# A change to a kernel

A Trainium2 kernel in raw Bass. Each change is traced through the code before it is run; then its result is given, and at the end why.

## The inputs

From the reference program:

~~~python
D_MODEL = 1024
BATCH = 1
SEQ = 256
DEPTH = 1
MEM_TOKENS = 256
EPS = 1e-6
MLA_HEADS = 8
MLA_NOPE = 64
MLA_ROPE = 32
MLA_V = 64
MLA_Q_RANK = 256
MLA_KV_RANK = 128
ROPE_BASE = 10000.0
Q_BLOCK = 128
HY_WIDTH = D_MODEL - MLA_HEADS * MLA_V
HY_ORDER = 2
HY_DIRS = 2
HY_BANDS = 16
HY_EMB = 1 + 2 * HY_BANDS
HY_FFN = 64
HY_TARGET = 1e-2
HY_FAST_PCT = 0.3
HY_SLOW_PCT = 1.5
OFF_Q = 0
OFF_KV = OFF_Q + MLA_Q_RANK
OFF_KR = OFF_KV + MLA_KV_RANK
OFF_HY = OFF_KR + MLA_ROPE
IN_COLS = OFF_HY + 3 * HY_WIDTH
MEM_HEADS = 4
MEM_HEAD_DIM = D_MODEL // MEM_HEADS
N_GROUPS = 4
EXPERTS_PER_GROUP = 8
TOP_K_IN_GROUP = 2
D_EXPERT = 256
D_MIX = D_MODEL
D_LRU = D_MIX // 2
D_ATTN = D_MIX - D_LRU
N_LRU_BLOCKS = 8
LRU_BLOCK = D_LRU // N_LRU_BLOCKS
CONV_WIDTH = 4
LRU_C = 8.0
N_HEADS = 8
HEAD_DIM = D_ATTN // N_HEADS
MOBA_BLOCK = 256
MOBA_TOPK = 3
Q_CHUNK = 32
REL_BUCKETS = 32
REL_MAX_DIST = 128
N_EXPERTS = N_GROUPS * EXPERTS_PER_GROUP
EXPERT_TOPK = 2
MOE_ROWS = 128
N_MOD = 6
def setup_inputs(seed=0):
    out = dict(first_inputs(seed))
    for name, value in second_inputs(seed + 1).items():
        if name != "x":
            out[name + "_2"] = value
    return out
def setup_inputs(seed=0):
    import zlib
    import numpy as np
    out = dict(_drawn_inputs(seed))
    spreads = {}
    factors = {'q_norm_g': 2.975,
     'hy_freq': 5.737,
     'attn_out_g': 3.166,
     'hy_out_g': 2.954,
     'cross_norm_g': 8.0,
     'mem_norm_g': 5.685,
     'ffn_norm_g': 3.702,
     'b_route_group': 7.656,
     'b_route_expert': 4.25,
     'final_norm_g': 20.798,
     'b_ada_2': 3.617,
     'conv_b_2': 8.0,
     'w_gate_a_2': 3.259,
     'b_gate_a_2': 64.0,
     'b_gate_x_2': 23.312,
     'rel_bias_2': 2.814,
     'norm_lru_g_2': 94.589,
     'norm_attn_g_2': 79.118,
     'ln1_b_2': 2.69,
     'b_router_group_2': 38.42,
     'b_router_expert_2': 60.756,
     'ln2_b_2': 2.76}
    for name, (base, spread) in spreads.items():
        noise = np.random.default_rng([zlib.crc32(name.encode()), seed]).standard_normal(out[name].shape)
        drawn = base * np.exp(spread * noise) if base else spread * noise
        out[name] = __import__('jax').numpy.asarray(drawn.astype(out[name].dtype))
    for name, factor in factors.items():
        out[name] = (out[name] * factor).astype(out[name].dtype)
    return out
~~~

## The kernel

This version passes the check below. Parts that the changes do not touch are left out, as marked.

~~~python
from contextlib import ExitStack
import concourse.bass as bass
import numpy as np
from concourse import mybir
F32 = mybir.dt.float32
F32R = mybir.dt.float32r
I32 = mybir.dt.int32
ALU = mybir.AluOpType
ACT = mybir.ActivationFunctionType
AXX = mybir.AxisListType.X
P = 128
S = 256
D = 1024
KD = D // P
TT = S // P
# ... lines 16 to 18 left out
HW = 512
ORDER = 2
EMB, FFN = 33, 64
XH, XHD = 4, 256
G, EPG = 4, 8
# ... lines 24 to 31 left out
EPS1, EPS2 = 1e-6, 1e-5
# ... lines 33 to 59 left out
def _tables():
# ... lines 61 to 85 left out
    scale = (NOPE + ROPE) ** -0.5
# ... lines 87 to 89 left out
    th = 2 * np.pi * tt * ff / (2 * S)
# ... lines 91 to 117 left out
UNITS = [("filt", 2048 + 2048 + 512 + 256 + 256 + 64 + 64), ("lat", KD * LAT), ("hy0", KD * HW), ("hy1", KD * HW), ("hy2", KD * HW),
# ... lines 119 to 123 left out
UNITS2 = [(n, 4096) for n in ("win0", "ada10", "ada11", "win2", "win3", "win1", "win4", "wp0", "wp1")]
# ... lines 125 to 129 left out
STAGES = [("f1", 1), ("f2", 1), ("f3_0", 4), ("hT", 4), ("sp0", 5), ("f3_1", 4), ("lat", 2), ("sp1", 5),
          ("hy0", 2), ("hy1", 2), ("hyT0", 2), ("latT", 2), ("hy2", 2), ("hyT1", 2),
          ("uq", 4), ("uk", 4), ("uv", 2), ("hyT2", 2), ("zs0", 4)]
STAGES += [("sc0", 1), ("sc1", 1)]
for _h in range(H1):
    STAGES += ([(f"ada{_h}", 1)] if _h < 6 else []) + [(f"pT{_h}", 1)] \
        + ([(f"adac{_h}", 1)] if _h < 6 else []) + ([(f"sc{_h + 2}", 1)] if _h + 2 < H1 else []) + [(f"pv{_h}", 1)]
    if _h == 2:
        STAGES += [("cv0", 2)]
    if _h == 5:
        STAGES += [("zs1", 4)]
STAGES += [("cv1", 2), ("memT", 4), ("mk", 4), ("mv", 4), ("mixT", 4), ("wo", 4), ("cT", 4), ("mq", 4),
           ("xs0", 1), ("xs1", 1)]
for _h in range(XH):
    STAGES += ([(f"ada{6 + _h}", 1)] if _h < 2 else []) + [(f"xT{_h}", 1)] \
        + ([(f"adac{6 + _h}", 1)] if _h < 2 else []) + ([(f"xs{_h + 2}", 1)] if _h + 2 < XH else []) + [(f"xv{_h}", 1)]
STAGES += [("mo", 4)]
def _moe_stages(b):
    ada = [[(f"ada{i}", 1), (f"adac{i}", 1)] if b == 1 else [] for i in (8, 9)]
    return [(f"rT{b}", 4), (f"rt{b}", 1)] + ada[0] + [(f"cnt{b}", 1)] + ada[1] + [("bias", 1)] * (b == 1) + [(f"gx{b}", 8), (f"swT{b}", 2)] \
# ... lines 150 to 162 stand in the diff
    for _j in range(_w):
        _b = _at[0][_j] if _at else (_n + _j) % 8
        PLACE_AT[_name, _j] = (_b, _used[_b])
        _used[_b] += 1
    _n += 0 if _at else _w
LAST = {"filt": ("sp1", 4), "lat": ("lat", 1), "hy0": ("hy0", 1), "hy1": ("hy1", 1), "hy2": ("hy2", 1), "mla": ("uv", 1)}
for _s, _st in (("mk", "mk"), ("mv", "mv"), ("wo", "wo"), ("mq", "mq"), ("mo", "mo")):
    LAST.update({f"{_s}0": (_st, 1), f"{_s}1": (_st, 3)})
LAST.update({f"ada{_i}": (f"adac{_i}", 0) for _i in range(12)})
LAST.update({f"win{_i}": (_st, 1) for _i, _st in enumerate(("xl", "yl", "aq", "ak", "av"))})
LAST.update({"wp0": ("wpb1", 0), "wp1": ("wpb1", 1)})
# ... lines 174 to 181 stand in the diff
MOMENTS = [(0, 0), (0, 1), (1, 0), (1, 1), (2, 1), (3, 0), (3, 1)]
DEVS = [(0, 0), (0, 1), "f", "a", (1, 0), (2, 0), (1, 1), (2, 1)]
NORMS = [(_t, 2) for _t in ("xn_x", "ao_n", "xn_m", "z_n", "xn_c", "xn_r1", "xn_u", "xn_r2")]
# ... lines 185 to 191 left out
def two_blocks(nc, A, out):
    ctx = ExitStack()
    with ctx:
# ... lines 195 to 197 left out
        def sem(name):
            if name not in made:
                made[name] = ctx.enter_context(nc.semaphore(name))
            return made[name]
        tab = sb("tab", [P, NTAB])
        col = sb("col", [P, NCOL])
        X = sb("X", [P, TT, D])
# ... lines 205 to 207 left out
        wr = sb("wr", [P, 2, KD * (G + NE)])
        keep = sb("keep", [P, 2 * (G + NE) + NE])
# ... lines 210 to 213 left out
        with ExitStack() as again:
# ... lines 215 to 217 left out
            HTf = twice("HT", [P, KD * S])
# ... lines 219 to 224 left out
        def three(ap, a):
            return ap.rearrange("p (a b) -> p a b", a=a)
        HT = three(HTf[:, :], KD)
# ... lines 228 to 230 left out
        def C(name, k=0, w=1, rows=P):
            return col[0:rows, COL_AT[name] + k:COL_AT[name] + k + w]
        ident, ones, stack = T("ident"), T("ones"), T("stack")
# ... lines 234 to 268 left out
        low_x, low_m = three(XNf[:, :], KD), three(area(12288, 2048), KD)
# ... lines 270 to 291 left out
        xc, rg, ig, aa, th, hh, gy, sq = [three(area(3072 + 1024 * i, 1024), 4) for i in range(8)]
        diag1 = three(area(10240, 1024), KD)
# ... lines 294 to 297 left out
        g1row = area(16256, 1024)
        aoT, loT, ao_low, lo_low = rg, ig, xc, aa
# ... lines 300 to 302 left out
        def take(pe, stage, j=0):
            b, use = place(stage, j)
            assert use == taken[b], (stage, j, taken)
            taken[b] += 1
            if use:
                pe.wait_ge(sem(f"bank_free{b}"), use)
            return bank[b]
        def full(last, stage, j=0):
            last.then_inc(sem(f"bank_full{place(stage, j)[0]}"), 1)
        def got(eng, stage, j=0):
            b, use = place(stage, j)
            eng.wait_ge(sem(f"bank_full{b}"), use + 1)
            return bank[b]
        def free(last, stage, j=0):
            last.then_inc(sem(f"bank_free{place(stage, j)[0]}"), 1)
        def ready(eng, stage, j=0):
            b, use = place(stage, j)
            eng.wait_ge(sem(f"bank_free{b}"), use + 1)
# ... lines 321 to 342 left out
        def R(ap):
            return bass.AP(rounded[ap.tensor.name], ap.offset, ap.ap)
# ... lines 345 to 351 left out
        def high(act, name, chunks):
            arrived(act, name)
            for c in chunks:
                if c >= 2:
                    if name in ("wp0", "wp1") and c == 3:
                        got(act, f"wpa{name[2]}", 1)
                    else:
                        act.wait_ge(sem("w_used"), 2 * SPLIT.index(name) + c - 1 - (name == "wp1"))
                w, h = part_at(name, c)
                nc.scalar.activation(R(h), w, ACT.Copy).then_inc(sem("w_high"), 1)
        def low(dve, name, chunks):
            for c in chunks:
                dve.wait_ge(sem("w_high"), chunks_to(name, c))
                w, h = part_at(name, c)
                nc.vector.tensor_tensor(R(w), w, R(h), ALU.subtract).then_inc(sem("w_low"), 1)
# ... lines 367 to 381 left out
        ssq_a, rstd_a, dev_a, eps_a, eps_2, idle = [stat(n) for n in (4, 4, 2, 2, 1, 1)]
# ... lines 383 to 388 left out
        gmx, gex, gsum, pgrp = route(2), three(route(8), TT), route(2), route(2)
        ohg, cand4, i1g = three(route(8), TT), three(route(8), TT), route(2)
        ein, ein2, cand8 = three(route(16), TT), three(route(16), TT), three(route(16), TT)
        spread = route(64).rearrange("p (t g e) -> p t g e", t=TT, g=G)
        m1, m2, i1, i2, ex2, w1, w2 = [route(2) for _ in range(7)]
# ... lines 394 to 454 left out
        def _(pe):
            mm, tr = nc.tensor.matmul, nc.tensor.transpose
# ... lines 457 to 465 left out
            def banks_of(stage):
                return [(stage, j) for j in range(4)]
# ... lines 468 to 495 left out
            def channel_out(stage, units, x, x_low, src):
                for u, name in enumerate(units):
                    ps = [take(pe, stage, 2 * u + i) for i in range(2)]
                    for c in range(CHUNKS):
                        channel_chunk(stage, u, name, c, ps, x, x_low, src)
            def channel_chunk(stage, u, name, c, ps, x, x_low, src):
                ready(pe, *src[c])
                pe.wait_ge(sem("w_low"), chunks_to(name, c))
                wl, wh = part_at(name, c)
                for a in range(2):
                    k = 2 * c + a
                    for i in range(4):
                        o = slice(i * P, (i + 1) * P)
                        last = three_pass(ps[i // 2][:, (i % 2) * S:(i % 2 + 1) * S],
                                          ((wh[:, a, o], wl[:, a, o]), (x[:, k, :], x_low[:, k, :])),
                                          k == 0 and i % 2 == 0, k == KD - 1 and i % 2 == 1)
                        if k == KD - 1 and i % 2:
                            full(last, stage, 2 * u + i // 2)
                if c < 2:
                    last.then_inc(sem("w_used"), 1)
# ... lines 516 to 712 left out
            def moe(b):
# ... lines 714 to 852 left out
                def pairs_T(stage, js):
                    for j in js:
# ... lines 855 to 858 left out
                        full(last, stage, j % 4)
                def scatter(pt):
# ... lines 861 to 863 left out
                    for t in range(TT):
                        for half in range(2):
                            tok, cols = slice(t * P, (t + 1) * P), slice(half * 512, (half + 1) * 512)
                            mm(acc[2 * t + half][:, :], R(swT[:, pt, tok]), R(ytok[:, pt, cols]), start=b == 2 and pt == 0,
                               stop=False)
                            last = mm(acc[2 * t + half][:, :], R(swT[:, pt, tok]), R(ytok_low[:, pt, cols]),
                                      start=False, stop=pt == NPAIR // P - 1)
                            if pt == NPAIR // P - 1:
                                full(last, f"sct{b}", 2 * t + half)
# ... lines 873 to 879 left out
            def gate_row(stage, dg, ready_sem):
                pe.wait_ge(sem(ready_sem), 1)
                for j in range(2):
                    ps = take(pe, stage, j)
                    full(mm(ps[:, :], ones, dg[:, 4 * j:4 * j + 4, :].rearrange("p a b -> p (a b)"),
                            start=True, stop=True), stage, j)
# ... lines 886 to 888 left out
            transposed("uT", XN, KD, "xn_u")
            channel_out("xl", ["win0"], HT, low_x, banks_of("uT"))
            ada_col(10)
            ada_col(11)
            channel_out("aq", ["win2"], HT, low_x, banks_of("uT"))
            pe.wait_ge(sem("gates_w"), 16)
            for j in range(2):
                ready(pe, "xl", j)
            for stage, o in (("ga", 0), ("gx", 4 * P)):
                for j in range(2):
                    ps = take(pe, stage, j)
                    for a in range(2):
                        i = 2 * j + a
                        last = mm(ps[:, a * S:(a + 1) * S], ROW[:, o + i * P:o + (i + 1) * P], xc[:, i, :],
# ... lines 903 to 908 stand in the diff
                mm(ps[:, 0:P], Q2[g:g + 64, i, 0:P], K2[g:g + 64, i, 0:P], start=True, stop=True)
                full(mm(ps[:, P:P + S], Q2[g:g + 64, i, P:S], K2[g:g + 64, i, :], start=True, stop=True), f"as{h}")
            def first_scores(c):
                if c == 1:
                    all_ready("aq", 2)
# ... lines 914 to 922 stand in the diff
                    wp_ps[u] = [take(pe, f"wpa{u}", t) for t in range(TT)]
                pe.wait_ge(sem("w_low"), chunks_to(f"wp{u}", c))
                wl, wh = part_at(f"wp{u}", c)
                for a in range(2):
                    i = 2 * c + a
                    for t in range(TT):
                        tok = slice(t * P, (t + 1) * P)
                        last = three_pass(wp_ps[u][t][:, :], ((loT[:, i, tok], lo_low[:, i, tok]), (wh[:, a, :], wl[:, a, :])),
                                          i == 0, i == 3)
                        if i == 3:
                            full(last, f"wpa{u}", t)
                if c == 0:
                    last.then_inc(sem("w_used"), 1)
            def wp_attention(t, u):
                ps = take(pe, f"wpb{t}", u)
                tok = slice(t * P, (t + 1) * P)
                for c in (2, 3):
                    pe.wait_ge(sem("w_low"), chunks_to(f"wp{u}", c))
                    wl, wh = part_at(f"wp{u}", c)
                    for a in range(2):
                        i = 2 * (c - 2) + a
                        ready(pe, f"ap{i}")
# ... lines 945 to 973 stand in the diff
                for c in range(3):
                    last = tr(ps[:, c * P:(c + 1) * P], prob2[:, h % 2, c * P:(c + 1) * P], ident)
                full(last, f"aT{h}")
# ... lines 977 to 982 left out
                if h % 2 == 0:
                    ap = take(pe, f"ap{h // 2}")
                g = slice(64 * (h % 2), 64 * (h % 2) + 64)
                hc = slice(h * 64, (h + 1) * 64)
                mm(ap[g, 0:S], V2[:, 0, hc], probT2[:, h % 2, 0:S], start=True, stop=False)
                last = mm(ap[g, P:S], V2[:, 1, hc], probT2[:, h % 2, S:S + P], start=False, stop=True)
                if h % 2:
                    full(last, f"ap{h // 2}")
                else:
# ... lines 992 to 999 stand in the diff
            moe(2)
        @block.scalar
        def _(act):
            A_ = nc.scalar.activation
            steps = [0]
            def link(ins):
                steps[0] += 1
                ins.then_inc(sem("act_step"), 1)
                act.wait_ge(sem("act_step"), steps[0])
            squared = [0]
            def square(junk_, src, total):
                if squared[0]:
                    act.wait_ge(sem("squares"), squared[0])
                squared[0] += 1
                A_(junk_, src, ACT.Square, accum_out=total).then_inc(sem("squares"), 1)
# ... lines 1015 to 1018 left out
            def channel_evac(stage, dst, n, scale, bias=None, even=0):
                for j in range(even, n, 2):
                    ps = got(act, stage, j)
                    for a in range(2):
                        k = 2 * j + a
                        src = ps[:, a * S:(a + 1) * S]
                        if scale is None:
                            last = A_(dst[:, k, :], src, ACT.Copy)
                        elif bias is None:
                            last = A_(dst[:, k, :], src, ACT.Copy, scale=scale(k))
                        else:
                            last = A_(dst[:, k, :], src, ACT.Identity, scale=scale(k), bias=bias(k))
                    free(last, stage, j)
            act.wait_ge(sem("tab"), 32)
            A_(mod[:, 0:8], C("c_2", 0, 8), ACT.Silu).then_inc(sem("silu_c"), 1)
            lam = C("lru_lambda_2", 0, 4)
            spa, spy = sp_l[:, 0:4], sp_l[:, 4:8]
            link(A_(spa, lam, ACT.Abs))
            A_(spy, spa, ACT.Exp, scale=-1.0).then_inc(sem("lam_exp"), 1)
# ... lines 1038 to 1045 left out
            def hyena_conv(third):
                if third:
                    got(act, f"hyT{third - 1}", 1)
                for j in range(2):
                    ps = got(act, f"hy{third}", j)
                    for a in range(2):
                        i = 4 * third + 2 * j + a
                        A_(conv_t[:, 2 * j + a, :], ps[:, a * S:(a + 1) * S], ACT.Identity,
                           scale=C("hy_conv_w", 12 + i), bias=C("hy_conv_b", i)).then_inc(sem("mid_tap"), 1)
# ... lines 1055 to 1076 left out
            def copies(stage, dsts):
                for j, dst in enumerate(dsts):
                    ps = got(act, stage, j)
                    free(A_(dst, ps[:, :], ACT.Copy), stage, j)
# ... lines 1081 to 1159 left out
            high_evac("cT", HT, 4, lambda k: C("cross_norm_g", k))
# ... lines 1161 to 1165 left out
            A_(QX[:, 4, :], ps[:, 0:S], ACT.Copy)
            free(A_(QX[:, 5, :], ps[:, S:2 * S], ACT.Copy), "mq", 2)
            def x_out(h):
                ps = got(act, f"xv{h}")
                A_(R(oT[:, 2 * h:2 * h + 2, :]), three(ps[:, :], 2), ACT.Copy).then_inc(sem("x_high"), 1)
            for h in range(XH):
# ... lines 1172 to 1175 left out
                for t in range(TT):
                    last = A_(prob[:, h % 2, t, :], ps[:, t * S:(t + 1) * S], ACT.Exp, bias=xmax[:, h, t:t + 1],
                              scale=float(XHD ** -0.5), accum_out=xsum[:, h, t:t + 1])
# ... lines 1179 to 1183 left out
                if h >= 1:
# ... lines 1185 to 1187 left out
                    free(A_(probT[:, (h - 1) % 2, :, :], three(ps[:, :], TT), ACT.Copy), f"xT{h - 1}")
            ps = got(act, f"xT{XH - 1}")
            got(act, f"xv{XH - 3}")
            free(A_(probT[:, (XH - 1) % 2, :, :], three(ps[:, :], TT), ACT.Copy), f"xT{XH - 1}")
# ... lines 1192 to 1196 left out
            def moe(b):
                if b == 1:
                    squares("r", lambda t: X[:, t, :], lambda t: XN[:, t, :], ssq_r,
                            lambda t: (ready(act, "mo", t), ready(act, "mo", 2 + t)))
                    gain, shift = (lambda k: C("ffn_norm_g", k)), None
                else:
                    gain, shift = (lambda k: mod[:, 32 + k:33 + k]), (lambda k: mod[:, 24 + k:25 + k])
# ... lines 1204 to 1215 stand in the diff
                    free(A_(brow[0:H1, :], ps[0:H1, :], ACT.Copy), "bias")
                    ready(act, "bias")
                    act.dma_start(bias_rows, brow[0:H1, :]).then_inc(sem("bias_out"), 16)
                for k in range(0, KD, 2):
                    ps = got(act, f"gx{b}", k)
                    if shift is None:
                        last = A_(xsT[:, k, 0:NPAIR], ps[:, :], ACT.Copy, scale=gain(k))
                    else:
                        last = A_(xsT[:, k, 0:NPAIR], ps[:, :], ACT.Identity, scale=gain(k), bias=shift(k))
                    free(last, f"gx{b}", k)
                for j in range(2):
                    ps = got(act, f"swT{b}", j)
                    for a in range(2):
                        last = A_(spare[:, 2 * j + a, :], ps[:, a * S:(a + 1) * S], ACT.Copy,
                                  accum_out=pair_w[:, 2 * j + a:2 * j + a + 1])
                    last.then_inc(sem("x_high"), 1)
                if b == 2:
                    copies("g2r", [g2row[:, 0:512], g2row[:, 512:1024]])
                gu_bank, guT_bank, d_bank, dT_bank = expert_banks(b)
                def silu(e):
                    act.wait_ge(sem(f"gsum{b}"), e + 1)
                    A_(sg, gu_sum[:, 0:2 * WIN], ACT.Silu).then_inc(sem(f"silu{b}"), 1)
                def evac_gu(e, first=False):
# ... lines 1239 to 1241 left out
                    A_(gu_sb, gu_bank[:, :], ACT.Copy).then_inc(sem(f"gu_sb{b}"), 1)
                def evac_down(e, first=False):
# ... lines 1244 to 1246 left out
                    A_(d_sb[:, 0:512], d_bank[0][:, :], ACT.Copy).then_inc(sem(f"d_lo{b}"), 1)
# ... lines 1248 to 1262 left out
                with act.If(n > 0):
                    with act.Fori(0, n) as j:
                        act.wait_ge(sem(f"extra_gu{b}"), j + 1)
                        A_(gu_sb, gu_bank[:, :], ACT.Copy).then_inc(sem(f"extra_gs{b}"), 1)
# ... lines 1267 to 1269 left out
                        A_(d_sb[:, 0:512], d_bank[0][:, :], ACT.Copy).then_inc(sem(f"extra_d{b}"), 1)
                if b == 1:
                    link(A_(dev_f, ones[:, 0:TT], ACT.Sqrt))
                for j in range(8):
                    ps = got(act, (f"yTa{b}", f"yTb{b}")[j // 4], j % 4)
                    A_(R(ytok[:, j // 2, (j % 2) * 512:(j % 2 + 1) * 512]), ps[:, :], ACT.Copy,
                       scale=pair_w[:, j // 2:j // 2 + 1]).then_inc(sem("x_high"), 1)
# ... lines 1277 to 1290 left out
            A_(dev_f, eps_f, ACT.Sqrt, scale=float(1 / (EPS2 * ALPHA ** 2))).then_inc(sem("dev"), 1)
# ... lines 1292 to 1296 left out
            for j in range(4):
                ps = got(act, "uT", j)
                for a in range(2):
                    k = 2 * j + a
                    src = ps[:, a * S:(a + 1) * S]
                    A_(low_x[:, k, :], src, ACT.Identity, scale=mod[:, 8 + k:9 + k], bias=mod[:, k:k + 1])
                    last = A_(R(HT[:, k, :]), src, ACT.Identity, scale=mod[:, 8 + k:9 + k], bias=mod[:, k:k + 1])
# ... lines 1304 to 1308 left out
            for j in range(2):
                ps = got(act, "xl", j)
                for a in range(2):
                    i = 2 * j + a
                    A_(xc[:, i, :], ps[:, a * S:(a + 1) * S], ACT.Identity, scale=C("conv_w_2", 12 + i),
                       bias=C("conv_b_2", i)).then_inc(sem("last_tap"), 1)
            high(act, "win2", (2, 3))
            high(act, "win3", (0, 1))
            for stage, dst, bias in (("ga", rg, "b_gate_a_2"), ("gx", ig, "b_gate_x_2")):
                for j in range(2):
                    ps = got(act, stage, j)
                    for a in range(2):
                        i = 2 * j + a
                        last = A_(dst[:, i, :], ps[:, a * S:(a + 1) * S], ACT.Sigmoid, bias=C(bias, i))
                    free(last, stage, j)
            high(act, "win3", (2,))
            act.wait_ge(sem("lam"), 1)
            ready(act, "ga", 1)
# ... lines 1327 to 1339 stand in the diff
                    got(act, f"aT{h - 2}")
                A_(prob2[:, h % 2, 0:P], score[:, 0:P], ACT.Exp, bias=amax[:, h, 0:1],
                   accum_out=asum[:, h, 0:1]).then_inc(sem("a_prob"), 1)
                A_(prob2[:, h % 2, P:P + S], score[:, P:P + S], ACT.Exp, bias=amax[:, h, 1:2],
                   accum_out=asum[:, h, 1:2]).then_inc(sem("a_prob"), 1)
            def attention_out(i):
                ps = got(act, f"ap{i}")
                if i == 0:
# ... lines 1348 to 1386 stand in the diff
            A_(dev_a, eps_a, ACT.Sqrt).then_inc(sem("dev"), 1)
            def deviation_of(i, t):
                act.wait_ge(sem("moments"), MOMENTS.index((i, t)) + 1)
                A_(dev_n[i][:, t:t + 1], mv_[i][:, t, 1:2], ACT.Sqrt, bias=eps_2).then_inc(sem("dev"), 1)
            junk2 = area(14336, 1024)
            deviation_of(1, 0)
            act.wait_ge(sem("x_mid"), 1)
            link(A_(junk2, X[:, 0, :], ACT.Copy, accum_out=sum_z))
            link(A_(mean_z, sum_z, ACT.Copy, scale=-1.0 / D))
            link(A_(junk2, X[:, 0, :], ACT.Square, bias=mean_z, accum_out=ssq_z))
            A_(dev_n[2][:, 0:1], ssq_z, ACT.Sqrt, scale=1.0 / D, bias=eps_2).then_inc(sem("dev"), 1)
            deviation_of(1, 1)
            deviation_of(2, 1)
            link(A_(idle, eps_2, ACT.Exp))
            moe(2)
        @block.vector
        def _(dve):
            V = nc.vector
            steps = [0]
            def link(ins):
                steps[0] += 1
                ins.then_inc(sem("dve_step"), 1)
                dve.wait_ge(sem("dve_step"), steps[0])
# ... lines 1410 to 1425 left out
            def channel_evac(stage, dst, n, scale, bias=None, even=1):
                for j in range(even, n, 2):
                    ps = got(dve, stage, j)
                    for a in range(2):
                        k = 2 * j + a
                        src = ps[:, a * S:(a + 1) * S]
                        if scale is None:
# ... lines 1433 to 1475 left out
            V.tensor_copy(cm[:, :, 0:1], mod[:, 0:8].unsqueeze(2)).then_inc(sem("cm"), 1)
# ... lines 1477 to 1520 left out
            def filter_parts(n):
                for t in range(TT):
# ... lines 1523 to 1537 left out
                    V.tensor_tensor(odd[:, t, :], filt_f, filt_b, ALU.subtract).then_inc(sem("parts"), 1)
# ... lines 1539 to 1564 left out
            V.tensor_copy(KT[64:128, :, :], latTb[64:128, 3:4, :].broadcast_to([64, H1, S])).then_inc(sem("k_rope"), 1)
# ... lines 1566 to 1655 left out
            def x_out(h):
# ... lines 1657 to 1659 left out
                free(V.tensor_tensor(R(low_m[:, 2 * h:2 * h + 2, :]), three(ps[:, :], 2), R(oT[:, 2 * h:2 * h + 2, :]),
                                     ALU.subtract), f"xv{h}")
            x_max(0)
            x_max(1)
            for h in range(XH):
                ready(dve, f"xs{h}")
                link(V.reciprocal(xinv[:, h, :], xsum[:, h, :]))
# ... lines 1667 to 1679 left out
            def first_hit(hit, values, cand, best, n):
                link(V.tensor_tensor(hit, values, best.unsqueeze(2).broadcast_to([P, TT, n]), ALU.is_equal))
                idx = T("g99" if n == G else "e99").unsqueeze(1).broadcast_to([P, TT, n])
                link(V.tensor_tensor(cand, hit, idx, ALU.mult))
                link(V.tensor_reduce(out=i1g, in_=cand, axis=AXX, op=ALU.min))
                link(V.tensor_tensor(hit, idx, i1g.unsqueeze(2).broadcast_to([P, TT, n]), ALU.is_equal))
            def moe(b):
                if b == 1:
                    normalised("r", lambda t: X[:, t, :], lambda t: XN[:, t, :], rstd_r, "xn_r1")
                    gain, shift = (lambda k: C("ffn_norm_g", k)), None
                else:
                    gain, shift = (lambda k: mod[:, 32 + k:33 + k]), (lambda k: mod[:, 24 + k:25 + k])
                channel_evac(f"rT{b}", HT, 4, gain, shift)
                for t in range(TT):
                    dve.wait_ge(sem("xn_high"), TT * (b - 1) + t + 1)
                    V.tensor_tensor(R(xn_low[:, t, :]), XN[:, t, :], R(xn_high[:, t, :]), ALU.subtract
                                    ).then_inc(sem("xn_low"), 1)
                ps = got(dve, f"rt{b}")
                dve.wait_ge(sem("bias_r"), 32)
                dve.wait_ge(sem("zeros"), 3)
                lg = three(ps[:, 0:128], TT)[:, :, 0:G + NE]
                free(V.tensor_tensor(L, lg, biasr[b - 1].unsqueeze(1).broadcast_to([P, TT, G + NE]), ALU.add), f"rt{b}")
# ... lines 1702 to 1712 stand in the diff
                link(V.reduce_sum(ein, spread.rearrange("p t g e -> p t e g"), AXX))
                link(V.reduce_max(m1, ein, AXX))
                first_hit(oh1, ein, cand8, m1, EPG)
# ... lines 1716 to 1730 stand in the diff
                link(V.tensor_tensor(w2, w1, ex2, ALU.mult))
                ps = got(dve, f"cnt{b}")
                link(V.tensor_copy(counts, ps[:, 2 * NE:3 * NE]))
                link(V.tensor_tensor_scan(incl, counts, zero32, 0.0, ALU.add, ALU.add))
                link(V.tensor_tensor(starts, incl, counts, ALU.subtract))
                free(V.tensor_tensor(posm, three(ps[:, 0:2 * NE], TT), starts.unsqueeze(1).broadcast_to([P, TT, NE]),
                                     ALU.add), f"cnt{b}")
                ready(dve, f"cnt{b}")
                for m, pos in ((M1, pos1), (M2, pos2)):
                    link(V.tensor_tensor(m, m, posm, ALU.mult))
                    link(V.reduce_sum(pos, m, AXX))
                iota = T("iota")
                for t in range(TT):
                    link(V.tensor_scalar(R(sel[:, t, :]), iota, pos1[:, t:t + 1], None, ALU.is_equal))
                    V.scalar_tensor_tensor(out=R(sel[:, t, :]), in0=iota, scalar=pos2[:, t:t + 1], in1=R(sel[:, t, :]),
# ... lines 1746 to 1757 left out
                if b == 2:
                    V.tensor_tensor(diag2, ident.unsqueeze(1).broadcast_to([P, KD, P]),
                                    mod[:, 40:48].unsqueeze(2).broadcast_to([P, KD, P]), ALU.mult).then_inc(sem("diag2"), 1)
                for k in range(1, KD, 2):
                    ps = got(dve, f"gx{b}", k)
# ... lines 1763 to 1766 left out
                    free(last, f"gx{b}", k)
                for j in range(2):
# ... lines 1769 to 1772 left out
                    free(V.tensor_scalar(R(swT[:, sw, :]), three(ps[:, :], 2), 0.0, None, ALU.is_gt), f"swT{b}", j)
# ... lines 1774 to 1801 left out
                def hidden(e, first=False):
                    dve.wait_ge(sem(f"guT_done{b}"), e + 1)
                    gate_sum().then_inc(sem(f"gsum{b}"), 1)
# ... lines 1805 to 1907 left out
            def block2_start(t):
                dve.wait_ge(sem("dev"), t + 1)
                link(V.reciprocal(rstd_n[0][:, t:t + 1], dev_u[:, t:t + 1]))
                V.tensor_scalar(XN[:, t, :], X[:, t, :], mv_[0][:, t, 0:1], rstd_n[0][:, t:t + 1],
                                ALU.subtract, ALU.mult).then_inc(sem("normed"), 1)
# ... lines 1913 to 1923 left out
            idb = ident.unsqueeze(1).broadcast_to([P, KD, P])
            for j in range(4):
                x_highs[0] += 1
                dve.wait_ge(sem("x_high"), x_highs[0])
                for k in (2 * j, 2 * j + 1):
                    last = V.tensor_tensor(R(low_x[:, k, :]), low_x[:, k, :], R(HT[:, k, :]), ALU.subtract)
                free(last, "uT", j)
                if j == 0:
                    low(dve, "win0", (1,))
            V.tensor_tensor(diag1, idb, mod[:, 16:24].unsqueeze(2).broadcast_to([P, KD, P]), ALU.mult
                            ).then_inc(sem("diag1"), 1)
            dve.wait_ge(sem("dev"), TT + 1)
            V.reciprocal(scale_f, dev_f)
            low(dve, "win0", (2, 3))
            low(dve, "win2", (0, 1))
            for j in range(2):
                ps = got(dve, "xl", j)
                for a in range(2):
# ... lines 1942 to 1944 left out
                    for back in (1, 2, 3):
                        last = V.scalar_tensor_tensor(out=c[:, back:S], in0=u[:, 0:S - back],
                                                      scalar=C("conv_w_2", 4 * (3 - back) + i), in1=c[:, back:S],
# ... lines 1948 to 1950 left out
                        elif a == 0:
                            link(last)
                free(last, "xl", j)
                low(dve, "win2", (2 + j,))
            modulation(10)
            modulation(11)
            low(dve, "win3", (0, 1))
# ... lines 1958 to 1979 stand in the diff
                return bass.AP(ap.tensor, ap.offset + step * (n - 1), [*ap.ap[:-1], [-step, n]])
            def a_max(h):
                ps = got(dve, f"as{h}")
# ... lines 1983 to 1987 left out
                V.tensor_reduce(out=amax[:, h, 0:1], in_=score[:, 0:P], axis=AXX, op=ALU.max, negate=True)
                V.tensor_reduce(out=amax[:, h, 1:2], in_=score[:, P:P + S], axis=AXX, op=ALU.max, negate=True
                                ).then_inc(sem("a_max"), 1)
            def a_norm(h):
                dve.wait_ge(sem("a_prob"), TT * (h + 1))
                link(V.reciprocal(ainv[:, h, :], asum[:, h, :]))
# ... lines 1994 to 1996 left out
            def attention_low(i):
# ... lines 1998 to 2000 left out
                free(V.scalar_tensor_tensor(out=R(ao_low[:, i, :]), in0=ps[:, 0:S], scalar=C("norm_attn_g_2", i),
                                            in1=R(aoT[:, i, :]), op0=ALU.mult, op1=ALU.subtract), f"ap{i}")
            mix = [gy[:, 2 * t:2 * t + 2, :].rearrange("p a b -> p (a b)") for t in range(TT)]
            def wp_lru(u):
                cols = slice(u * 512, (u + 1) * 512)
                for t in range(TT):
                    ps = got(dve, f"wpa{u}", t)
                    link(V.scalar_tensor_tensor(out=mix[t], in0=ps[:, :], scalar=rstd_a[:, 2 + t:3 + t],
                                                in1=g1row[:, cols], op0=ALU.mult, op1=ALU.mult))
                    x = X[:, t, cols]
                    free(V.scalar_tensor_tensor(out=x, in0=x, scalar=scale_f[:, t:t + 1], in1=mix[t], op0=ALU.mult, op1=ALU.add),
                         f"wpa{u}", t)
                for t in range(TT):
                    ready(dve, f"wpa{u}", t)
            def wp_attention(t):
                for u in range(2):
                    cols = slice(u * 512, (u + 1) * 512)
                    ps = got(dve, f"wpb{t}", u)
                    link(V.scalar_tensor_tensor(out=mix[u], in0=ps[:, :], scalar=rstd_a[:, t:t + 1],
                                                in1=g1row[:, cols], op0=ALU.mult, op1=ALU.mult))
                    free(V.tensor_tensor(X[:, t, cols], X[:, t, cols], mix[u], ALU.add), f"wpb{t}", u)
# ... lines 2022 to 2031 stand in the diff
                if h >= 2 and h % 2 == 0:
                    dve.wait_ge(sem("a_even"), h // 2)
                elif h >= 2:
                    got(dve, f"ap{h // 2 - 1}")
                free(V.tensor_copy(probT2[:, h % 2, :], ps[:, 0:3 * P]), f"aT{h}")
                if 1 <= h and h + 1 < H1:
                    a_norm(h + 1)
                if h + 2 < H1:
# ... lines 2040 to 2074 stand in the diff
                dve.wait_ge(sem("dev"), DEVS.index((i, t)) + 1)
                link(V.reciprocal(rstd_n[i][:, t:t + 1], dev_n[i][:, t:t + 1]))
            def mid_norm(t):
                moments_of(1, t)
                dve.wait_ge(sem("rows"), 48)
                dve.wait_ge(sem("moments"), MOMENTS.index((1, t)) + 1)
                link(V.scalar_tensor_tensor(out=X[:, t, :], in0=X[:, t, :], scalar=mv_[1][:, t, 0:1],
                                            in1=ROW[:, 0:1024], op0=ALU.subtract, op1=ALU.mult))
# ... lines 2083 to 2094 left out
            V.tensor_scalar(XN[:, 1, :], X[:, 1, :], mv_[2][:, 1, 0:1], rstd_n[2][:, 1:2],
                            ALU.subtract, ALU.mult).then_inc(sem("normed"), 1)
            norm_done("xn_r2")
            def full_layer_norm(i, rows, done, before=lambda t: None):
                for t in range(TT):
# ... lines 2100 to 2103 left out
                    link(V.scalar_tensor_tensor(out=X[:, t, :], in0=X[:, t, :], scalar=mv_[i][:, t, 0:1],
                                                in1=ROW[:, 0:1024], op0=ALU.subtract, op1=ALU.mult))
# ... lines 2106 to 2129 left out
            def link(ins):
                steps[0] += 1
                ins.then_inc(sem("pool_step"), 1)
                pool.wait_ge(sem("pool_step"), steps[0])
# ... lines 2134 to 2281 left out
~~~

## The check

Each version is built for the chip and then run in the instruction-level simulator with its race detector on. The run must end, and the outputs must be finite and agree with the reference within bounds. A version can fail by a data race, a semaphore race, a deadlock, NaN or inf, wrong values, a read of memory that it has not written, or a refusal by the build. The simulator fills memory that was never written with NaN and refuses most reads of bytes that still belong to an earlier tile.

## Change 1, to the kernel above

~~~diff
--- before.py
+++ after.py
@@ -150,13 +150,13 @@
         + [("g2r", 2)] * (b == 2) + [(f"yTa{b}", 4), (f"sct{b}", 4), (f"yTb{b}", 4)]
 STAGES += _moe_stages(1)
 STAGES += [("ada10", 1), ("ada11", 1)]
-STAGES += [("uT", 4), ("xl", 2), ("adac10", 1), ("adac11", 1), ("aq", 2), ("ga", 2), ("gx", 2), ("ak", 2)]
+STAGES += [("uT", 4), ("xl", 2), ("adac10", 1), ("adac11", 1), ("aq", 2), ("ga", 2), ("gx", 2), ("ak", 2), ("g1r", 2)]
 STAGES += [("yl", 2, (6, 7)), ("av", 2, (4, 5)), ("as0", 1, (0,)), ("as1", 1, (1,))]
 for _h in range(H1):
     STAGES += [(f"aT{_h}", 1, (2,))] + ([(f"as{_h + 2}", 1, (_h % 2,))] if _h + 2 < H1 else [])
-    STAGES += {2: [("g1r", 2, (6, 7))], 4: [("wpa0", 2, (6, 7))], 6: [("lss", 1, (0,)), ("wpa1", 2, (4, 5))]}.get(_h, [])
+    STAGES += {1: [("wpa0", 2, (6, 7))], 3: [("lss", 1, (5,))], 5: [("wpa1", 2, (6, 7))], 7: [("asa", 1, (0,)), ("ass", 1, (0,))]}.get(_h, [])
     STAGES += [(f"ap{_h // 2}", 1, ((3, 4, 5, 3)[_h // 2],))] if _h % 2 == 0 else []
-STAGES += [("wpb0", 2, (0, 1)), ("ass", 1, (3,)), ("wpb1", 2, (2, 6))]
+STAGES += [("wpb0", 2, (1, 2)), ("wpb1", 2, (4, 5))]
 STAGES += _moe_stages(2)
 PLACE_AT, _n, _used = {}, 0, [0] * 8
 for _name, _w, *_at in STAGES:
@@ -174,8 +174,7 @@
 SPLIT = ["lat", "hy0", "hy1", "hy2", "mk0", "mk1", "mv0", "mv1", "wo0", "wo1", "mq0", "mq1", "mo0", "mo1",
          "win0", "win2", "win3", "win1", "win4", "wp0", "wp1"]
 CHUNKS = KD // 2
-PARTS = [(_s, _c) for _s in SPLIT[:-4] for _c in range(CHUNKS)] \
-    + [("win1", 0), ("win1", 1), *(("win4", _c) for _c in range(CHUNKS)), ("win1", 2), ("win1", 3)] \
+PARTS = [(_s, _c) for _s in SPLIT[:-2] for _c in range(CHUNKS)] \
     + [(_s, _c) for _c0 in (0, 2) for _s in ("wp0", "wp1") for _c in (_c0, _c0 + 1)]
 SQUARES = [("x", 2), ("l", 4), ("ao", 2), ("m", 2), ("z", 2), ("c", 2), ("r", 2), ("f", 4)]
 ROOTS = [(_t, 1) for _t in ("x", "lq", "lkv", "ao", "m", "z", "c", "r", "lru", "ln3")]
@@ -903,6 +902,7 @@
                                   start=True, stop=True)
                     full(last, stage, j)
             channel_out("ak", ["win3"], HT, low_x, banks_of("uT"))
+            gate_row("g1r", diag1, "diag1")
             def a_scores(h):
                 g, i = 64 * (h % 2), h // 2
                 ps = take(pe, f"as{h}")
@@ -914,9 +914,7 @@
                     all_ready("ak", 2)
                     a_scores(0)
                     a_scores(1)
-            yl_ps = [take(pe, "yl", i) for i in range(2)]
-            for c in range(2):
-                channel_chunk("yl", 0, "win1", c, yl_ps, HT, low_x, banks_of("uT"))
+            channel_out("yl", ["win1"], HT, low_x, banks_of("uT"))
             token_out("av", ["win4"], HT, low_x, banks_of("uT"), between=first_scores)
             def wp_lru(u, c):
                 if c == 0:
@@ -945,29 +943,26 @@
                         last = three_pass(ps[:, :], ((aoT[:, i, tok], ao_low[:, i, tok]), (wh[:, a, :], wl[:, a, :])),
                                           i == 0, i == 3)
                 full(last, f"wpb{t}", u)
-            def token_sums(stage, src):
-                ps = take(pe, stage)
-                for t in range(TT):
-                    for i in range(4):
-                        last = mm(ps[:, t:t + 1], src[:, i, t * P:(t + 1) * P], ones[:, 0:1], start=i == 0, stop=i == 3)
-                full(last, stage)
+            def token_sums(ps, src, chunks):
+                for t in range(TT):
+                    for i in chunks:
+                        last = mm(ps[:, t:t + 1], src[:, i, t * P:(t + 1) * P], ones[:, 0:1], start=i == chunks[0], stop=i == chunks[-1])
+                return last
             wp_ps = {}
             def beside(h):
-                if h < 2:
-                    channel_chunk("yl", 0, "win1", 2 + h, yl_ps, HT, low_x, banks_of("uT"))
-                elif h == 2:
-                    gate_row("g1r", diag1, "diag1")
-                elif h == 4:
+                if h == 1:
                     pe.wait_ge(sem("lo_low"), 1)
                     wp_lru(0, 0)
-                elif h == 5:
+                elif h == 2:
                     wp_lru(0, 1)
-                elif h == 6:
-                    pe.wait_ge(sem("squared"), 6)
-                    token_sums("lss", sq)
-                    wp_lru(1, 0)
+                elif h == 3:
+                    pe.wait_ge(sem("squared"), 4)
+                    full(token_sums(take(pe, "lss"), sq, range(4)), "lss")
+                elif h in (5, 6):
+                    wp_lru(1, h - 5)
                 elif h == 7:
-                    wp_lru(1, 1)
+                    pe.wait_ge(sem("squared"), 7)
+                    full(token_sums(take(pe, "asa"), th, range(3)), "asa")
             for h in range(H1):
                 pe.wait_ge(sem("a_norm"), TT * (h + 1))
                 ps = take(pe, f"aT{h}")
@@ -992,8 +987,7 @@
                     last.then_inc(sem("a_even"), 1)
             wp_attention(0, 0)
             pe.wait_ge(sem("squared"), 8)
-            ready(pe, "ap3")
-            token_sums("ass", th)
+            full(token_sums(take(pe, "ass"), th, (3,)), "ass")
             wp_attention(0, 1)
             wp_attention(1, 0)
             wp_attention(1, 1)
@@ -1204,12 +1198,12 @@
                 channel_evac(f"rT{b}", HT, 4, gain, shift)
                 for t in range(TT):
                     A_(R(xn_high[:, t, :]), XN[:, t, :], ACT.Copy).then_inc(sem("xn_high"), 1)
-                act.wait_ge(sem("g_diff"), b)
-                A_(gex, cand4, ACT.Exp).then_inc(sem("g_exp"), 1)
                 if b == 1:
                     ada_evac(8)
                 act.wait_ge(sem("e_diff"), b)
                 A_(ex2, m2, ACT.Exp).then_inc(sem("e_exp"), 1)
+                act.wait_ge(sem("g_diff"), b)
+                A_(gex, cand4, ACT.Exp).then_inc(sem("g_exp"), 1)
                 if b == 1:
                     ada_evac(9)
                     ps = got(act, "bias")
@@ -1327,13 +1321,19 @@
             for i in range(4):
                 A_(th[:, i, :], rg[:, i, :], ACT.Tanh, scale=sp8[:, i:i + 1])
             high(act, "win3", (3,))
+            high(act, "win1", (0, 1))
             for i in range(4):
                 last = A_(aa[:, i, :], rg[:, i, :], ACT.Exp, scale=sp8n[:, i:i + 1])
             last.then_inc(sem("decay"), 1)
-            high(act, "win1", (0, 1))
+            copies("g1r", [g1row[:, 0:512], g1row[:, 512:1024]])
             act.wait_ge(sem("mult2"), 1)
             A_(th[:, :, :], th[:, :, :], ACT.Sqrt).then_inc(sem("mult"), 1)
-            high(act, "win4", (0, 1, 2))
+            high(act, "win1", (2, 3))
+            high(act, "win4", (0, 1))
+            for j in range(2):
+                ps = got(act, "yl", j)
+                free(A_(gy[:, 2 * j:2 * j + 2, :], three(ps[:, :], 2), ACT.Gelu_apprx_tanh), "yl", j)
+            high(act, "win4", (2, 3))
             def a_exp(h):
                 act.wait_ge(sem("a_max"), h + 1)
                 if h >= 2:
@@ -1348,39 +1348,30 @@
                     act.wait_ge(sem("lru_in"), 1)
                 A_(th[:, i, :], ps[:, 0:S], ACT.Square).then_inc(sem("squared"), 1)
                 A_(R(aoT[:, i, :]), ps[:, 0:S], ACT.Copy, scale=C("norm_attn_g_2", i)).then_inc(sem("x_high"), 1)
+            act.wait_ge(sem("lru_out"), 1)
+            for i in range(4):
+                A_(R(loT[:, i, :]), hh[:, i, :], ACT.Copy, scale=C("norm_lru_g_2", i)).then_inc(sem("lo_g"), 1)
             a_exp(0)
-            high(act, "win4", (3,))
+            high(act, "wp0", (0, 1))
             a_exp(1)
-            high(act, "win1", (2, 3))
+            for i in range(4):
+                A_(sq[:, i, :], hh[:, i, :], ACT.Square).then_inc(sem("squared"), 1)
             copies("av", [V2[:, t, :] for t in range(TT)])
             for h in range(H1):
                 if h + 2 < H1:
                     a_exp(h + 2)
-                if h == 2:
-                    for j in range(2):
-                        ps = got(act, "yl", j)
-                        free(A_(gy[:, 2 * j:2 * j + 2, :], three(ps[:, :], 2), ACT.Gelu_apprx_tanh), "yl", j)
                 if h in (2, 4, 6):
                     attention_out(h // 2 - 1)
+                if h == 1:
+                    high(act, "wp1", (0, 1))
                 if h == 2:
-                    high(act, "wp0", (0, 1))
+                    high(act, "wp0", (2,))
                 if h == 3:
-                    copies("g1r", [g1row[:, 0:512], g1row[:, 512:1024]])
-                    act.wait_ge(sem("lru_out"), 1)
-                    for i in range(4):
-                        A_(R(loT[:, i, :]), hh[:, i, :], ACT.Copy, scale=C("norm_lru_g_2", i)).then_inc(sem("lo_g"), 1)
-                    for i in range(4):
-                        A_(sq[:, i, :], hh[:, i, :], ACT.Square).then_inc(sem("squared"), 1)
-                if h == 4:
-                    high(act, "wp1", (0, 1))
-                if h == 5:
-                    high(act, "wp0", (2,))
+                    high(act, "wp0", (3,))
                 if h == 6:
-                    high(act, "wp0", (3,))
+                    high(act, "wp1", (2,))
                     act.wait_ge(sem("zeros"), 1)
                     link(A_(idle, eps_2, ACT.Sqrt))
-                if h == 7:
-                    high(act, "wp1", (2,))
             attention_out(3)
             high(act, "wp1", (3,))
             ready(act, "ass")
@@ -1702,11 +1693,6 @@
                 ready(dve, f"rt{b}")
                 lgg = L[:, :, 0:G]
                 link(V.reduce_max(gmx, lgg, AXX))
-                V.tensor_tensor(cand4, lgg, gmx.unsqueeze(2).broadcast_to([P, TT, G]), ALU.subtract
-                                ).then_inc(sem("g_diff"), 1)
-                dve.wait_ge(sem("g_exp"), b)
-                link(V.reduce_sum(gsum, gex, AXX))
-                link(V.reciprocal(pgrp, gsum))
                 first_hit(ohg, lgg, cand4, gmx, G)
                 le = L[:, :, G:G + NE].rearrange("p t (g e) -> p t g e", g=G)
                 link(V.tensor_tensor(spread, le, ohg.unsqueeze(3).broadcast_to([P, TT, G, EPG]), ALU.mult))
@@ -1716,15 +1702,20 @@
                 link(V.scalar_tensor_tensor(out=ein2, in0=oh1, scalar=NEG, in1=ein, op0=ALU.mult, op1=ALU.add))
                 link(V.reduce_max(i2, ein2, AXX))
                 first_hit(oh2, ein2, cand8, i2, EPG)
-                V.tensor_tensor(m2, i2, m1, ALU.subtract).then_inc(sem("e_diff"), 1)
                 for oh, m in ((oh1, M1), (oh2, M2)):
                     link(V.tensor_tensor(m.rearrange("p t (g e) -> p t g e", g=G),
                                          ohg.unsqueeze(3).broadcast_to([P, TT, G, EPG]),
                                          oh.unsqueeze(2).broadcast_to([P, TT, G, EPG]), ALU.mult))
                 V.tensor_tensor(M12, M1, M2, ALU.add).then_inc(sem("hot"), 1)
+                V.tensor_tensor(m2, i2, m1, ALU.subtract).then_inc(sem("e_diff"), 1)
+                V.tensor_tensor(cand4, lgg, gmx.unsqueeze(2).broadcast_to([P, TT, G]), ALU.subtract
+                                ).then_inc(sem("g_diff"), 1)
                 if b == 1:
                     modulation(8)
                 dve.wait_ge(sem("e_exp"), b)
+                dve.wait_ge(sem("g_exp"), b)
+                link(V.reduce_sum(gsum, gex, AXX))
+                link(V.reciprocal(pgrp, gsum))
                 link(V.tensor_scalar(w2, ex2, 1.0, None, ALU.add))
                 link(V.reciprocal(w1, w2))
                 link(V.tensor_tensor(w1, w1, pgrp, ALU.mult))
@@ -1958,22 +1949,27 @@
             channel_evac("aq", Q2, 2, None, even=0)
             channel_evac("aq", Q2, 2, None, even=1)
             low(dve, "win3", (2, 3))
+            low(dve, "win1", (0, 1))
             dve.wait_ge(sem("decay"), 1)
             for j in range(2):
                 ready(dve, "gx", j)
             link(V.tensor_tensor(hh, aa, aa, ALU.mult))
             V.scalar_tensor_tensor(out=th, in0=hh, scalar=1.0, in1=th, op0=ALU.add, op1=ALU.mult).then_inc(sem("mult2"), 1)
-            low(dve, "win1", (0, 1))
             channel_evac("ak", K2, 2, None, even=0)
             channel_evac("ak", K2, 2, None, even=1)
+            low(dve, "win1", (2, 3))
             link(V.tensor_tensor(ig, ig, xc, ALU.mult))
-            low(dve, "win4", (0, 1))
             dve.wait_ge(sem("mult"), 1)
             V.tensor_tensor(ig, ig, th, ALU.mult).then_inc(sem("lru_in"), 1)
             dve.wait_ge(sem("lru_in"), 1)
             for i in range(4):
                 V.tensor_tensor_scan(hh[:, i, :], aa[:, i, :], ig[:, i, :], 0.0, ALU.mult, ALU.add).then_inc(sem("scanned"), 1)
-            low(dve, "win4", (2,))
+            low(dve, "win4", (0, 1))
+            for j in range(2):
+                ready(dve, "yl", j)
+            dve.wait_ge(sem("scanned"), 4)
+            V.tensor_tensor(hh, hh, gy, ALU.mult).then_inc(sem("lru_out"), 1)
+            low(dve, "win4", (2, 3))
             dve.wait_ge(sem("bias_in"), 32)
             def backwards(ap):
                 step, n = ap.ap[-1]
@@ -2022,10 +2018,14 @@
                 for u in range(2):
                     ready(dve, f"wpb{t}", u)
             a_max(0)
-            low(dve, "win4", (3,))
+            dve.wait_ge(sem("lo_g"), 4)
+            for i in range(4):
+                last = V.scalar_tensor_tensor(out=R(lo_low[:, i, :]), in0=hh[:, i, :], scalar=C("norm_lru_g_2", i),
+                                              in1=R(loT[:, i, :]), op0=ALU.mult, op1=ALU.subtract)
+            last.then_inc(sem("lo_low"), 1)
             a_norm(0)
             a_max(1)
-            low(dve, "win1", (2, 3))
+            low(dve, "wp0", (0, 1))
             a_norm(1)
             for h in range(H1):
                 ps = got(dve, f"aT{h}")
@@ -2040,35 +2040,30 @@
                     a_max(h + 2)
                 if h in (2, 4, 6):
                     attention_low(h // 2 - 1)
+                if h == 1:
+                    low(dve, "wp1", (0, 1))
                 if h == 2:
-                    for j in range(2):
-                        ready(dve, "yl", j)
-                    dve.wait_ge(sem("scanned"), 4)
-                    V.tensor_tensor(hh, hh, gy, ALU.mult).then_inc(sem("lru_out"), 1)
+                    low(dve, "wp0", (2,))
                 if h == 3:
-                    low(dve, "wp0", (0, 1))
-                    dve.wait_ge(sem("lo_g"), 4)
-                    for i in range(4):
-                        last = V.scalar_tensor_tensor(out=R(lo_low[:, i, :]), in0=hh[:, i, :], scalar=C("norm_lru_g_2", i),
-                                                      in1=R(loT[:, i, :]), op0=ALU.mult, op1=ALU.subtract)
-                    last.then_inc(sem("lo_low"), 1)
+                    low(dve, "wp0", (3,))
                 if h == 4:
-                    low(dve, "wp1", (0, 1))
-                if h == 5:
-                    low(dve, "wp0", (2,))
-                if h == 6:
-                    low(dve, "wp0", (3,))
-                if h == 7:
                     ps = got(dve, "lss")
                     free(V.tensor_copy(ssq_a[:, 2:4], ps[:, 0:2]), "lss")
-                    low(dve, "wp1", (2,))
+                if h == 5:
                     dve.wait_ge(sem("roots"), upto(ROOTS, "lru"))
                     wp_lru(0)
+                if h == 6:
+                    low(dve, "wp1", (2,))
+                if h == 7:
+                    wp_lru(1)
+                    ps = got(dve, "asa")
+                    free(V.tensor_scalar(ssq_a[:, 0:2], ps[:, 0:TT], 1.0 / HW, EPS2, ALU.mult, ALU.add), "asa")
             attention_low(3)
             low(dve, "wp1", (3,))
             ps = got(dve, "ass")
-            free(V.tensor_scalar(eps_a, ps[:, 0:TT], 1.0 / HW, EPS2, ALU.mult, ALU.add), "ass")
-            wp_lru(1)
+            ready(dve, "asa")
+            free(V.scalar_tensor_tensor(out=eps_a, in0=ps[:, 0:TT], scalar=1.0 / HW, in1=ssq_a[:, 0:2],
+                                        op0=ALU.mult, op1=ALU.add), "ass")
             dve.wait_ge(sem("dev"), DEVS.index("a") + 1)
             link(V.reciprocal(rstd_a[:, 0:2], dev_a))
             def root(i, t):
~~~

### Trace

1. Hunks in order.
   - STAGES: `g1r` moves to round-robin after `ak`. `wpa0` (6,7) goes to h=1, `lss` (5) to h=3, `wpa1` (6,7) to h=5, and `asa`/`ass` (0) to h=7. `wpb0` becomes (1,2) and `wpb1` (4,5).
   - PARTS: plain SPLIT order up to win4.
   - PE: `g1r` after `ak`, `yl` whole, `token_sums` takes a bank and chunks, new `beside`, and `ass` sums chunk 3 only.
   - ACT and DVE in `moe`: `gex`/`g_exp` moves after `e_exp`, and `cand4`, `gsum`, `pgrp` move later.
   - ACT: win1, g1r, yl, loT, sq and wp chunks come earlier.
   - DVE: win1/win4 lows, `lru_out`, `lo_low`, `wp_lru`, and the `asa` partial in `ssq_a[:, 0:2]`.

2. Placement. The widths before `uT`, taking H1 = 8, sum to 181, so `uT` is 5,6,7,0. Then `xl` 1,2; `adac10` 3; `adac11` 4; `aq` 5,6; `ga` 7,0; `gx` 1,2; `ak` 3,4; `g1r` 5,6. The order per bank:
   - bank 0: ga1, as0, as2, as4, as6, asa, ass
   - bank 1: gx0, as odd, wpb0[0]
   - bank 2: gx1, aT0..7, wpb0[1]
   - bank 3: ak0, ap0, ap3
   - bank 4: ak1, av0, ap1, wpb1[0]
   - bank 5: aq0, g1r0, av1, lss, ap2, wpb1[1]
   - bank 6: aq1, g1r1, yl0, wpa0, wpa1
   - bank 7: ga0, yl1, wpa0, wpa1

   The PE takes them in that order: lss at beside(3) precedes ap2 at h=4, and asa precedes ass. The assert in `take` holds.

3. Does the shifted round-robin harm `moe(2)`? Its `rT2` moves from 5,6,7,0 to 7,0,1,2, and the other stages follow `place`. `expert_banks(b)` is left out. It takes b, but whether it follows `place` cannot be read.

4. Chunk order. The counts in `chunks_to` require ACT and DVE to follow PARTS. ACT runs win3 (0,1),(2),(3); win1 (0,1),(2,3); win4 (0,1),(2,3); wp0 (0,1); wp1 (0,1) at h=1; wp0 2 at h=2; wp0 3 at h=3; wp1 2 at h=6; wp1 3 at the end. DVE runs the same sequence. Both equal the new PARTS.

5. `w_used`. win1 has index 17, so c=2 waits 35, which is the first increment from `yl`. wp0 c=2 waits 38+1=39, given by beside(1), and ACT needs it at h=2. wp1 c=2 waits 40+1-1=40, given by beside(5), and ACT needs it at h=6. wp0 c=3 waits for wpa0 full from beside(2). wp1 c=3 waits for wpa1 full from beside(6). Every producer is reachable.

6. Can the prologue deadlock? ACT's g1r copies precede its `mult2` wait. PE g1r needs ak finished, hence win3 lows (2,3), which DVE issues before waiting `decay`. It also needs aq freed, done earlier still. DVE's low win1 (0,1) before `decay` needs ACT's high win1 (0,1), now before `decay` too. `yl` then takes bank 6 after g1r1 is freed. High win1 (2,3) follows the PE's first yl chunks, and DVE lowers them after evacuating ak. ACT's gelu on yl needs only those lows, and win4 lows (0,1) precede DVE's wait for yl. No cycle shows.

7. LRU buffers. `lru_out` is raised after `scanned` reaches 4 and yl is freed. ACT then writes loT = `ig`, whose last reader was the scan, and raises `lo_g` to 4. DVE waits 4 before writing lo_low = `aa`, also read last by the scan. ACT has no DVE dependence between `lru_out` and `lo_g`, so DVE's wait after `a_max(0)` is met. PE waits `lo_low` at beside(1).

8. Is `sq` free? `sq` starts at 3072+7*1024 = 10240, which is exactly `diag1`. The PE reads diag1 in `g1r`. ACT's `copies("g1r", ...)` waits both bank-full signals before the squares, so the overwrite is ordered. `g1row` (16256) is written earlier than before. Other tenants of that area stand in omitted lines.

9. Does DVE read g1row safely after its copy moved? ACT frees g1r1 on bank 6 before the PE can fill yl0 and wpa0 there. PE's av1 and lss on bank 5 follow g1r0's free. DVE receives `lss` and `wpa0` before the product, so both halves are covered.

10. Head loop at h=1. beside(1) takes wpa0 after ACT freed yl. Low wp0 (0,1) is issued before the loop. At h=3 `squared` ≥ 4 is exactly the four `sq` squares, issued before all `th` squares, and bank 5 waits for av1's copy. At h=4 ap2 waits for DVE to free lss. DVE reaches this after aT4, a_even 2, a_max(6) and attention_low(1), all supplied without ap2. `as6` must come before ap2, as STAGES lists it.

11. h=5: the PE needs wpa0 freed before `wp_lru(1, 0)`. DVE frees it in its h=5 step, after `a_max(7)`, which needs as7. Is `a_scores(7)` issued before `beside(5)`? Lines 977 to 982 are omitted; STAGES puts `as{h+2}` ahead of the side work. With that order no wait closes on itself. DVE also needs the `roots` signal for "lru". Its input lss is copied at h=4, and its producer is in omitted lines. ACT's h=6 wait for 40 then follows.

12. h=6 and h=7. beside(6) finishes wpa1, and DVE's `wp_lru(1)` consumes it at h=7. `squared` reaches 7 with attention_out(2) at ACT h=6, so beside(7) reads th chunks 0 to 2 written. attention_out(3) writes chunk 3, which is disjoint. `mix` reuses gy, which the product that raises `lru_out` reads on DVE; DVE's later wait for `lo_g` 4, raised by ACT after its wait for `lru_out`, orders the overwrite.

13. Sums. `asa` starts at 0 and stops at 2. `ass` with `(3,)` starts and stops on one matmul. Each column group closes before the next opens, so the bank-wide bit clear described in the Trainium skill's PSUM page breaks no running sum. DVE stores asa/HW + EPS2 and waits `ready(dve, "asa")`. It then adds ass/HW: the same total as before. Columns 0:2 are apart from lss's 2:4. Each operation has one PSUM tensor input, which is legal.

14. Removed `ready(pe, "ap3")`. `ass` no longer uses bank 3, th[3] is guarded by `squared` ≥ 8, and `wp_attention` has its own `ready(pe, f"ap{i}")`. Nothing lost.

15. Router. `first_hit` leaves `gmx` and L unchanged and uses `cand4` only as scratch, with links. The later write to `cand4` raises `g_diff`. DVE raises e_diff then g_diff, and ACT waits in that order. `gsum` and `pgrp` are formed after `g_exp` and before `w1*pgrp`. For b=1 `ada_evac(8)` precedes e_diff on ACT, so modulation(8) is not starved. The order is closed.

16. Weighing. The riskiest points are the wpa1 reuse of banks 6,7 at h=5, closed by DVE's `free(..., f"wpa{u}", t)`, and sq over diag1, closed by `got` in `copies`. Residual risk lies in the omitted Pool order, `expert_banks` and the area of g1row. No printed line yields a fault, so the forecast is a pass.

Verdict before the run: it passes the check (chance of passing: 77 in 100).

### Result

The version passed the check. It also gave the right result on a Trainium2 chip.

## Why change 1 passed

A near version deadlocked:

~~~text
DeadlockException: Deadlock detected!
simulate(): machine quiescent with 26 timeline(s) still parked — deadlock:
  core 0 I-3546: parked on SemWait { wait: SyncWait { sync_type: semaphore, id: 134, ant_name: Some("bank_free0"), wait_mode: sem_ge_imm, wait_value: Some(31), wait_reg: None }, receive_overhead_ns: 12 }
  core 0 I-4889: parked on SemWait { wait: SyncWait { sync_type: semaphore, id: 114, ant_name: Some("bank_full7"), wait_mode: sem_ge_imm, wait_value: Some(28), wait_reg: None }, receive_overhead_ns: 8 }
[cut]
~~~

From that version to this one:

~~~diff
--- before.py
+++ after.py
@@ -1375,5 +1375,5 @@
             attention_out(3)
             high(act, "wp1", (3,))
-            act.wait_ge(sem("eps_a"), 1)
+            ready(act, "ass")
             A_(dev_a, eps_a, ACT.Sqrt).then_inc(sem("dev"), 1)
             def deviation_of(i, t):
@@ -2063,6 +2063,6 @@
             ps = got(dve, "ass")
             ready(dve, "asa")
-            V.scalar_tensor_tensor(out=eps_a, in0=ps[:, 0:TT], scalar=1.0 / HW, in1=ssq_a[:, 0:2],
-                                   op0=ALU.mult, op1=ALU.add).then_inc(sem("eps_a"), 1)
+            free(V.scalar_tensor_tensor(out=eps_a, in0=ps[:, 0:TT], scalar=1.0 / HW, in1=ssq_a[:, 0:2],
+                                        op0=ALU.mult, op1=ALU.add), "ass")
             dve.wait_ge(sem("dev"), DEVS.index("a") + 1)
             link(V.reciprocal(rstd_a[:, 0:2], dev_a))
~~~

The near version breaks at the last use of bank 0 before `moe(2)`. DVE's `free(V.scalar_tensor_tensor(out=eps_a, ...), "ass")` does two jobs: it releases the bank, and through `ready(act, "ass")` it tells ACT that `eps_a` is written.

The count, from the code: bank 0 has 23 uses in the 181 round-robin places before `uT`. Then come `uT` 3, `ga` 1, `as0`, `as2`, `as4`, `as6`, `asa` and `ass`, so `ass` is the 31st use. The next is `rT2` 1, whose `take` waits for `bank_free0` at 31.

In the near version that instruction increments `eps_a` instead. ACT's matching `act.wait_ge(sem("eps_a"), 1)` is met, but `bank_free0` stops at 30. That is the message's wait value of 31, so I-3546 is likely PE's `take` of `rT2` 1. Bank 7 has 27 uses up to `wpa1`, so `rT2` 0 is its 28th. I-4889, on `bank_full7` at 28, is likely ACT's evacuation of `rT2` 0, which PE never delivers.

The deciding rule comes from the code: `take` waits for as many releases as the bank has had earlier uses, so each use needs one `free`. The passing version keeps it, and ran correctly in the simulator and on the chip.

The trace in hindsight. The forecast was right. The placement in step 2 (181 places, `uT` on 5,6,7,0) and the waits 35, 39 and 40 in step 5 recount correctly. The place the near version broke was only half traced: step 2 ends bank 0 with `ass`, step 3 puts `rT2` on 7,0,1,2, and step 13 checks the sum but not its `free` or ACT's `ready(act, "ass")`. Steps 3, 8, 10, 11 and 16 lean on left-out lines (`expert_banks`, other users of `g1row`, the place of `a_scores` in the loop, the producer of `roots`). The result settles that none of them breaks this version.

To carry over. When PSUM stages move or their signals are rewritten, count the releases of each bank up to its next `take`, and check that a new completion semaphore has not replaced the `free` of the last stage there.
